# A change to a kernel

A Trainium2 kernel in raw Bass. Each change is traced through the code before it is run; then its result is given, and at the end why.

## The inputs

From the reference program:

~~~python
D_MODEL = 1024
BATCH = 1
SEQ = 512
DEPTH = 2
CHUNK = 64
N_MIXERS = 2
N_LAYERS_A = (DEPTH + 1) // 2
N_LAYERS_B = DEPTH // 2
EPS = 1e-6
DN_HEADS = 8
DN_DK = 128
DN_DV = 128
DN_CONV = 4
DN_QK = DN_HEADS * DN_DK
DN_V = DN_HEADS * DN_DV
DN_CONV_DIM = 2 * DN_QK + DN_V
DN_IN = DN_CONV_DIM + DN_V + 2 * DN_HEADS
SW_HEADS = 16
SW_KV_HEADS = 4
SW_HEAD_DIM = 64
SW_GROUPS = SW_HEADS // SW_KV_HEADS
SW_WINDOW = 128
SW_WINDOW_CHUNKS = SW_WINDOW // CHUNK
SW_IN = (SW_HEADS + 2 * SW_KV_HEADS) * SW_HEAD_DIM
ROPE_THETA = 10000.0
D_FF = 4 * D_MODEL
PLE_DIM = 256
kernel_name = "hybrid_deltanet_swa_sink_encoder"
_drawn_inputs = setup_inputs
def setup_inputs(seed: int = 0) -> dict:
    key = jax.random.key(seed)
    ks = jax.random.split(key, 24)
    f32 = jnp.float32
    nrm = lambda k, shape, scale: jax.random.normal(k, shape, f32) * scale
    return {
        "x": nrm(ks[0], (BATCH, SEQ, D_MODEL), 1.0),
        "p": nrm(ks[1], (DEPTH, BATCH, SEQ, PLE_DIM), 1.0),
        "positions": jax.random.randint(ks[2], (BATCH, 1), 0, 4096, jnp.int32)
                     + jnp.arange(SEQ, dtype=jnp.int32)[None, :],
        "norm_mix": 1.0 + nrm(ks[3], (DEPTH, D_MODEL), 0.02),
        "norm_mlp": 1.0 + nrm(ks[4], (DEPTH, D_MODEL), 0.02),
        "norm_ple": 1.0 + nrm(ks[5], (DEPTH, D_MODEL), 0.02),
        "norm_final": 1.0 + nrm(ks[6], (D_MODEL,), 0.02),
        "dn_w_in": nrm(ks[7], (N_LAYERS_A, D_MODEL, DN_IN), D_MODEL ** -0.5),
        "dn_conv_w": nrm(ks[8], (N_LAYERS_A, DN_CONV, DN_CONV_DIM), DN_CONV ** -0.5),
        "dn_a_log": jnp.log(jax.random.uniform(ks[9], (N_LAYERS_A, DN_HEADS), f32, 1.0, 16.0)),
        "dn_dt_bias": 1.0 + nrm(ks[10], (N_LAYERS_A, DN_HEADS), 0.1),
        "dn_norm_w": 1.0 + nrm(ks[11], (N_LAYERS_A, DN_DV), 0.02),
        "dn_w_out": nrm(ks[12], (N_LAYERS_A, DN_V, D_MODEL), DN_V ** -0.5),
        "sw_w_in": nrm(ks[13], (N_LAYERS_B, D_MODEL, SW_IN), D_MODEL ** -0.5),
        "sw_b_in": nrm(ks[14], (N_LAYERS_B, SW_IN), 0.02),
        "sw_sinks": nrm(ks[15], (N_LAYERS_B, SW_HEADS), 0.5),
        "sw_w_out": nrm(ks[16], (N_LAYERS_B, SW_HEADS * SW_HEAD_DIM, D_MODEL), (SW_HEADS * SW_HEAD_DIM) ** -0.5),
        "sw_b_out": nrm(ks[17], (N_LAYERS_B, D_MODEL), 0.02),
        "mlp_w_up": nrm(ks[18], (DEPTH, D_MODEL, D_FF), D_MODEL ** -0.5),
        "mlp_w_down": nrm(ks[19], (DEPTH, D_FF, D_MODEL), D_FF ** -0.5),
        "ple_w_proj": nrm(ks[20], (DEPTH, PLE_DIM, D_MODEL), PLE_DIM ** -0.5),
        "ple_w_gate": nrm(ks[21], (DEPTH, D_MODEL, D_MODEL), D_MODEL ** -0.5),
    }
def setup_inputs(seed=0):
    import zlib
    import numpy as np
    out = dict(_drawn_inputs(seed))
    spreads = {}
    factors = {'norm_mix': 3.163,
     'norm_mlp': 2.704,
     'norm_ple': 64.0,
     'norm_final': 7.349,
     'dn_dt_bias': 43.844,
     'dn_norm_w': 5.718,
     'sw_b_in': 13.629,
     'sw_sinks': 64.0,
     'sw_b_out': 39.712,
     'dn_a_log': 5.94}
    for name, (base, spread) in spreads.items():
        noise = np.random.default_rng([zlib.crc32(name.encode()), seed]).standard_normal(out[name].shape)
        drawn = base * np.exp(spread * noise) if base else spread * noise
        out[name] = __import__('jax').numpy.asarray(drawn.astype(out[name].dtype))
    for name, factor in factors.items():
        out[name] = (out[name] * factor).astype(out[name].dtype)
    return out
~~~

## The kernel

This version passes the check below. Parts that the changes do not touch are left out, as marked.

~~~python
import math
from contextlib import ExitStack
import numpy as np
import concourse.bass as bass
from concourse import mybir
F32 = mybir.dt.float32
F32R = mybir.dt.float32r
I32 = mybir.dt.int32
ALU = mybir.AluOpType
ACT = mybir.ActivationFunctionType
AX = mybir.AxisListType.X
P = 128
D = 1024
S = 512
KT = D // P
NT = S // P
CH = 64
EPS = 1e-6
HEADS_A = 8
CONV = 4
GATE_COLS = 2 * HEADS_A
EARLY = HEADS_A - 2
HD = 64
KVH = 4
GRP = 4
HALF = HD // 2
# ... lines 27 to 32 left out
SCALE = HD ** -0.5
TWO_PI = (6.28125, 0.0019350051879882812, 3.019916050561733e-07)
def hybrid_trunk(nc, x, p, positions, norm_mix, norm_mlp, norm_ple, norm_final,
# ... lines 36 to 39 left out
    with ctx:
        def sb(name, shape, dt=F32):
            return ctx.enter_context(nc.sbuf_tensor(name, shape, dt))
        def sem(name):
            return ctx.enter_context(nc.semaphore(name))
# ... lines 45 to 49 left out
        psum = ctx.enter_context(nc.psum_tensor("psum", [P, 8, S], F32))
        bank = [psum[:, i, :] for i in range(8)]
        ropeC, ropeS = sb("ropeC", [P, S]), sb("ropeS", [P, S])
        ident = sb("ident", [P, P])
# ... lines 54 to 60 left out
        def rng(i):
            return slice(i * P, (i + 1) * P)
# ... lines 63 to 72 left out
        def load_square(sp, n, view):
            s = n % 2
            dst = wRaw[:, s, :].rearrange("p (k n) -> p k n", k=KT)
# ... lines 76 to 115 left out
        def product(o, wh, wl, xh, xl, first, last):
            nc.tensor.matmul(o, wh, xh, start=first, stop=False)
            nc.tensor.matmul(o, wl, xh, start=False, stop=False)
            return nc.tensor.matmul(o, wh, xl, start=False, stop=last)
# ... lines 120 to 124 left out
        sinks = sb("sinks", [P, KVH, GRP])
# ... lines 126 to 128 left out
        def sbd(name, shape, dt=F32):
            return dn_mem.enter_context(nc.sbuf_tensor(name, shape, dt))
# ... lines 131 to 161 left out
        def consts_sp(sp):
# ... lines 163 to 176 left out
            for j in range(GRP):
                for f in range(2):
                    src = sw_b_in[0, 0:D].rearrange("(g j f i) -> j f g i", g=KVH, j=GRP, f=2)[j:j + 1, f]
                    sp.dma_start(rowsB[R_BQ + 2 * j + f:R_BQ + 2 * j + f + 1, :].rearrange("o (g i) -> o g i", g=KVH), src).then_inc(late_in, 16)
            for f in range(2):
                src = sw_b_in[0, D:D + KVH * HD].rearrange("(o g f i) -> o f g i", o=1, g=KVH, f=2)[:, f]
# ... lines 183 to 238 left out
        def consts_pool(pool):
            g = nc.gpsimd
            def keep(view, base, pattern, cm):
                g.affine_select(out=view, in_=view, compare_op=ALU.is_ge, fill=0.0, base=base,
                                pattern=pattern, channel_multiplier=cm)
                pool.drain()
# ... lines 245 to 291 left out
        def first_tr_pe(pe):
# ... lines 293 to 302 left out
            nc.tensor.transpose(bank[4][:, 0:P], rowsA[:], ident[:]).then_inc(cols_done, 1)
# ... lines 304 to 313 left out
        def first_tr_act(act):
            act.wait_ge(cols_done, 1)
            nc.scalar.copy(colsA[:], bank[4][:, 0:R_NORMW + 1]).then_inc(cols_ok, 1)
            act.drain()
            for k in range(KT):
                act.wait_ge(x_tr, KT + k + 1)
                nc.scalar.activation(aH[:, k, :], bank[XB[k % 4]], ACT.Copy, scale=gains[:, 0, k:k + 1]).then_inc(x_hi, 1)
# ... lines 321 to 324 left out
        def first_tr_dve(dve):
            dve.wait_ge(cols_ok, 1)
            for k in range(KT):
                dve.wait_ge(x_hi, k + 1)
                nc.vector.scalar_tensor_tensor(out=aL[:, k, :], in0=bank[XB[k % 4]], scalar=gains[:, 0, k:k + 1],
                                               in1=aH[:, k, :].bitcast(F32), op0=ALU.mult, op1=ALU.subtract).then_inc(x_lo, 1)
# ... lines 331 to 344 left out
        def gates_act(act):
            act.wait_ge(const_in, N_CONST)
            nc.scalar.copy(gwH[:], gw[:]).then_inc(gw_hi, 1)
        def gates_act2(act):
            act.wait_ge(gateT_done, 1)
            nc.scalar.copy(kHatT[0:GATE_COLS, :], bank[4][0:GATE_COLS, :]).then_inc(gateT_ok, 1)
            prep_hi(act, 1, 1)
            act.wait_ge(cols_done, 2)
            nc.scalar.copy(colsB[:], bank[7][:, 0:R_BK + 2]).then_inc(cols_ok, 1)
# ... lines 354 to 360 left out
            nc.scalar.activation(gt[:, 3], gt[:, 3], ACT.Tanh, scale=0.5).then_inc(gate_e, 1)
        def gates_act3(act):
            act.wait_ge(gate_cum, 1)
            nc.scalar.activation(gate[:, :, EG_:EL_ + 1, :].rearrange("p h q t -> p q h t"), cums, ACT.Exp).then_inc(gate_e, 1)
        def gates_dve(dve):
            v = nc.vector
            dve.wait_ge(gw_hi, 1)
            v.tensor_tensor(gwL[:], gw[:], gwH[:].bitcast(F32), ALU.subtract).then_inc(gw_lo, 1)
        def gates_dve2(dve):
# ... lines 370 to 372 left out
            v.tensor_tensor(gt[:, 0], logits[:, :, HEADS_A:].rearrange("p t h -> p h t"),
                            dtB[:].unsqueeze(2).to_broadcast([P, HEADS_A, NT]), ALU.add).then_inc(gate_v, 1)
# ... lines 375 to 405 left out
        def gates_pe2(pe):
            pe.wait_ge(rope_ok, 1)
            pe.wait_ge(late_in, N_LATE)
            nc.tensor.transpose(bank[7][:, 0:P], rowsB[:], ident[:]).then_inc(cols_done, 1)
# ... lines 410 to 446 left out
        NL = len(LEVELS)
# ... lines 448 to 498 left out
        def load_dn(sp, h, j):
            for i in range(2):
                dst = wRaw[:, j, i * D:(i + 1) * D].rearrange("p (k n) -> p k n", k=KT)
                sp.dma_start(dst, dn_in_v[:, :, bass.ds(h * P + (2 * j + i) * D, P)]).then_inc(panel_in[j], PANEL_INC // 2)
# ... lines 503 to 507 left out
        def dn_out_sp(sp):
            for m in range(4):
                n = N_DNOUT + m
                sp.wait_ge(panel_lo, n - 1)
                dst = wRaw[:, n % 2, 0:EARLY * 256].rearrange("p (k n) -> p k n", k=EARLY)
                v = dn_w_out[0][0:EARLY * P, 256 * m:256 * m + 256].rearrange("(k p) n -> p k n", p=P)
                for q in range(2):
                    ks = slice(q * EARLY // 2, (q + 1) * EARLY // 2)
                    sp.dma_start(dst[:, ks, :], v[:, ks, :]).then_inc(panel_in[n % 2], PANEL_INC // 2)
# ... lines 517 to 562 left out
        def taps_act(act, h, b, first=False):
# ... lines 564 to 566 left out
            for c in range(CONV):
                last = nc.scalar.activation(taps[:, c, c:S], bank[b % 2][:, 0:S - c], ACT.Copy,
                                            scale=convW[:, CONV - 1 - c, bass.ds(b * HEADS_A + h, 1)])
# ... lines 570 to 577 left out
        def tanh_act(act, h, b):
# ... lines 579 to 581 left out
            nc.scalar.activation(tanhT, taps[:, 0, :], ACT.Tanh, scale=0.5).then_inc(tanh_ok, 1)
# ... lines 583 to 595 left out
        def z_act(act, h):
            act.wait_ge(tile_done, 4 * h + 4)
            act.wait_ge(feat_ok, 4 * h + 2)
            nc.scalar.activation(tanhT, bank[1], ACT.Tanh, scale=0.5).then_inc(tanh_ok, 1)
# ... lines 600 to 612 left out
        def dn_step_pe(pe, b, a, p, s, out0=None):
# ... lines 614 to 622 left out
            a_ = 1 - s
            def walk(n):
# ... lines 625 to 630 left out
                nc.tensor.matmul(bank[BW][:, P:2 * P], qF[s][:, rng(n)], state[:], start=True, stop=True).then_inc(ws_done, 1)
# ... lines 632 to 660 left out
            def decay():
                pe.wait_ge(gA_ok, a + 1)
                per_tile(lambda t: nc.tensor.matmul(bank[BY][:, rng(t)], gA[:, t, :], maskIncl[:], start=True, stop=True)).then_inc(dec_done, 1)
# ... lines 664 to 670 left out
            def keys_tr():
                pe.wait_ge(dec_ok, a + 1)
                per_tile(lambda t: nc.tensor.transpose(bank[BY][:, rng(t)], kF[a_][:, rng(t)], ident[:])).then_inc(ktr_done, 1)
            def base_tr():
                pe.wait_ge(x1_ok, a + 1)
                per_tile(lambda t: nc.tensor.transpose(bank[BZ][:, rng(t)], invT[:, t, :], ident[:])).then_inc(xtr_done, 1)
# ... lines 677 to 692 left out
            def inv_tr(i):
# ... lines 694 to 696 left out
                per_tile(lambda t: nc.tensor.transpose(bank[BZ][:, rng(t)], inv[:, t, :], ident[:])).then_inc(xtr_done, 1)
            def values_tr():
                pe.wait_ge(feat_ok, 4 * a + 4)
                per_tile(lambda t: nc.tensor.transpose(bank[BZ][:, rng(t)], vF[:, rng(t)], ident[:])).then_inc(vtr_done, 1)
            def out_tr():
# ... lines 702 to 704 left out
                per_tile(lambda t: nc.tensor.transpose(bank[BS][:, rng(t)], oTok[:, t, :], ident[:])).then_inc(otr_done, 1)
# ... lines 706 to 759 left out
        def dn_step_act(act, b, a, p, s, n):
            c_ = nc.scalar
            def q_part(n):
# ... lines 763 to 765 left out
                c_.activation(oTok[:, n, :], bank[BW][:, P:2 * P], ACT.Copy, scale=hc[:, s, EG_, n:n + 1]).then_inc(oq_ok, 1)
            def tail(part):
# ... lines 768 to 772 left out
                else:
                    act.wait_ge(y_ok, b + 1)
                    c_.copy(bH[:, b, :], yF[:]).then_inc(yh_ok, 1)
            def inverse(i):
                act.wait_ge(xtr_done, (NL + 1) * a + i + 1)
                dst = inv if i == 0 else solT[1 - s] if i == NL else invT
                c_.copy(dst, t4(bank[BZ])).then_inc(xtr_ok, 1)
# ... lines 780 to 787 left out
            c_.activation(decT, t4(bank[BY]), ACT.Exp).then_inc(dec_ok, 1)
# ... lines 789 to 814 left out
        def dn_step_dve(dve, b, a, p, s, n, reused):
            v = nc.vector
            tt, stt = v.tensor_tensor, v.scalar_tensor_tensor
            a_ = 1 - s
# ... lines 819 to 829 left out
            def advance(n):
# ... lines 831 to 842 left out
                else:
                    dve.wait_ge(oq_ok, 3 * b + n)
                    tt(oTok[:, n, :], oTok[:, n, :], bank[BO][:, P:2 * P], ALU.add).then_inc(o_ok, 1)
            def tail(part):
# ... lines 847 to 856 left out
                elif part == 1:
# ... lines 858 to 861 left out
                    tt(oTok[:], oTok[:], bc(os4[:, 3, :]), ALU.mult).then_inc(on_ok, 1)
# ... lines 863 to 865 left out
                else:
                    dve.wait_ge(yh_ok, b + 1)
                    tt(bL[:, b, :], yF[:], bH[:, b, :].bitcast(F32), ALU.subtract).then_inc(yl_ok, 1)
            def masked(i):
                dve.wait_ge(t_done, NL * a + i + 1)
                tt(tMask, t4(bank[BY]), bm(maskLev[:, i, :]), ALU.mult).then_inc(t_ok, 1)
            def grown(i):
                dve.wait_ge(p_done, NL * a + i + 1)
                tt(inv, inv, t4(bank[BX]), ALU.subtract).then_inc(x_ok, 1)
# ... lines 875 to 898 left out
            tt(cK[:, a_, :], kc[:, 0, :], hc[:, a_, B_, :], ALU.mult).then_inc(c_ok, 1)
# ... lines 900 to 911 left out
            tt(invT, bm(ident[:]), invT, ALU.subtract).then_inc(x1_ok, 1)
            advance(1)
            dve.wait_ge(ktr_done, a + 1)
            tt(kDec[a_], t4(bank[BY]), bc(hc[:, a_, ED_, :]), ALU.mult).then_inc(kd_ok, 1)
# ... lines 916 to 922 left out
            tt(attT[a_], t4(bank[BX]), decM, ALU.mult).then_inc(att_ok, 1)
# ... lines 924 to 934 left out
            for i in range(1, NL):
# ... lines 936 to 946 left out
                if i == VTR:
                    dve.wait_ge(vtr_done, a + 1)
                    dve.wait_ge(vs_ok, a + 1)
                    tt(vSc[:, a_], t4(bank[BZ]), bc(kc[:, 1, :]), ALU.mult).then_inc(vs_tok, 1)
# ... lines 951 to 1035 left out
        acc = sb("acc", [P, KT, S])
        pleT = sb("pleT", [P, KT, S])
        mlp_mem = ExitStack()
        mlp_mem.__enter__()
        def sbm(name, shape, dt=F32):
            return mlp_mem.enter_context(nc.sbuf_tensor(name, shape, dt))
# ... lines 1042 to 1050 left out
        next_lo = sem("next_lo")
# ... lines 1052 to 1072 left out
        def next_act(act, u, m):
# ... lines 1074 to 1076 left out
            if NEXT[u] is None:
                nc.scalar.activation(sqT[:, m % 2, :], hT[:, m, :], ACT.Square).then_inc(sq_done, 1)
                nc.scalar.activation(acc[:, m, :], hT[:, m, :], ACT.Copy, scale=gains[:, u + 1, m:m + 1]).then_inc(next_hi, 1)
                return
            nc.scalar.activation(NEXT[u][0][:, m, :], hT[:, m, :], ACT.Copy, scale=gains[:, u + 1, m:m + 1]).then_inc(next_hi, 1)
            nc.scalar.activation(sqT[:, m % 2, :], hT[:, m, :], ACT.Square).then_inc(sq_done, 1)
        def next_dve(dve, u, m):
# ... lines 1084 to 1086 left out
            nc.vector.scalar_tensor_tensor(out=NEXT[u][1][:, m, :], in0=hT[:, m, :], scalar=gains[:, u + 1, m:m + 1],
                                           in1=NEXT[u][0][:, m, :].bitcast(F32), op0=ALU.mult, op1=ALU.subtract).then_inc(next_lo, 1)
# ... lines 1089 to 1105 left out
        def norm_dve(dve, u):
# ... lines 1107 to 1115 left out
            nc.vector.tensor_tensor(diag[:], ident[:].unsqueeze(1).to_broadcast([P, NT, P]),
                                    rCol.unsqueeze(2).to_broadcast([P, NT, P]), ALU.mult).then_inc(n_diag, 1)
# ... lines 1118 to 1120 left out
        def norm_act(act, u):
            act.wait_ge(n_bc, u + 1)
            nc.scalar.copy(rBC[:], bank[7]).then_inc(n_ok, 1)
# ... lines 1124 to 1153 left out
        def dn_last_pe(pe):
            pe.wait_ge(panel_lo, N_DNLAST + 1)
            s = N_DNLAST % 2
            def part(m, k):
# ... lines 1158 to 1164 left out
            for m in range(4):
                part(m, 1).then_inc(tile_done, 1)
            for m in range(4, KT):
                pe.wait_ge(res_ok, m - 3)
                part(m, 0)
                part(m, 1).then_inc(tile_done, 1)
# ... lines 1171 to 1184 left out
        def up_pe(pe, i, g, n0, u, X, Y, first):
            for m in range(KT):
# ... lines 1187 to 1192 left out
                for k in range(KT):
                    if m == 0 and first:
                        pe.wait_ge(next_lo, 8 * u - 8 + k + 1)
                    c = panel_tile(s, k, m % 2)
                    last = product(bank[m % 2], wH[:, s, c], wL[:, s, c], X[0][:, k, :], X[1][:, k, :], k == 0, k == KT - 1)
                last.then_inc(tile_done, 1)
        def down_pe(pe, i, g, n0, u, Y):
            for m in range(KT):
# ... lines 1201 to 1206 left out
                for k in range(KT):
# ... lines 1208 to 1210 left out
                    last = product(bank[4 + m % 2], wH[:, s, c], wL[:, s, c], Y[0][:, k, :], Y[1][:, k, :], k == 0, k == KT - 1)
# ... lines 1212 to 1228 left out
        def up_dve(dve, i, g, n0, Y, extra):
            for m in range(KT):
# ... lines 1231 to 1236 left out
                nc.vector.tensor_tensor(Y[1][:, m, :], hid2[:, m % 2, :], Y[0][:, m, :].bitcast(F32), ALU.subtract).then_inc(hid_lo, 1)
        def down_dve(dve, i, g, n0, u, last, extra):
            for m in range(KT):
# ... lines 1240 to 1242 left out
                nc.vector.tensor_tensor(acc[:, m, :], bank[4 + m % 2], acc[:, m, :], ALU.add).then_inc(down_read, 1)
                if last:
                    dve.drain()
                    nc.vector.tensor_tensor(acc[:, m, :], acc[:, m, :], rSq[:], ALU.mult)
                    dve.drain()
                    nc.vector.tensor_tensor(hT[:, m, :], acc[:, m, :], hT[:, m, :], ALU.add).then_inc(res_ok, 1)
# ... lines 1249 to 1253 left out
        def mlp_pool(pool, i, u):
            nc.gpsimd.memset(acc[:], 0.0).then_inc(acc_zero, 1)
# ... lines 1256 to 1294 left out
        def mlp_sp(sp, i, n0):
            up, down = mlp_w_up[i], mlp_w_down[i]
            with sp.Fori(0, GROUPS) as g:
# ... lines 1298 to 1304 left out
                for j in range(4):
                    n = n0 + 8 * g + 4 + j
                    sp.wait_ge(panel_lo, n - 1)
                    for q in range(2):
                        v = down[bass.ds(g * D + q * S, S), 256 * j:256 * j + 256].rearrange("(k p) n -> p k n", p=P)
# ... lines 1310 to 1313 left out
        def ple_in_pe(pe, i):
            pe.wait_ge(p_in, 16 * (i + 1))
            for c in range(2):
                for t in range(NT):
                    last = nc.tensor.transpose(bank[2 + c][:, rng(t)], pTok[:, t, rng(c)], ident[:])
                last.then_inc(ptr_done, 1)
        def ple_in_act(act, i):
            for c in range(2):
                act.wait_ge(ptr_done, 2 * i + c + 1)
                nc.scalar.copy(pH[:, c, :], bank[2 + c]).then_inc(p_hi, 1)
        def ple_in_dve(dve, i):
            for c in range(2):
                dve.wait_ge(p_hi, 2 * i + c + 1)
                nc.vector.tensor_tensor(pL[:, c, :], bank[2 + c], pH[:, c, :].bitcast(F32), ALU.subtract).then_inc(p_lo, 1)
        def ple_pe(pe, i, n0, u, X):
            pe.wait_ge(panel_lo, n0 + 1)
            pe.wait_ge(p_lo, 2 * i + 2)
            for m in range(KT):
                if m >= 4:
                    pe.wait_ge(ple_ok, 8 * i + m - 3)
                for k in range(2):
                    c = slice(k * D + m * P, k * D + m * P + P)
                    last = product(bank[m % 4], wH[:, n0 % 2, c], wL[:, n0 % 2, c], pH[:, k, :], pL[:, k, :], k == 0, k == 1)
                last.then_inc(tile_done, 1)
            norm_pe_sum(pe, u - 1)
            for m in range(KT):
# ... lines 1340 to 1344 left out
                for k in range(KT):
                    if m == 0:
                        pe.wait_ge(next_lo, 8 * u - 8 + k + 1)
                    c = panel_tile(0, k, m % 2)
                    last = product(bank[4 + m % 2], wH[:, n % 2, c], wL[:, n % 2, c], X[0][:, k, :], X[1][:, k, :], k == 0, k == KT - 1)
# ... lines 1350 to 1352 left out
        def ple_act(act, i, n0, u):
            for m in range(KT):
# ... lines 1355 to 1357 left out
                nc.scalar.copy(pleT[:, m, :], bank[m % 4]).then_inc(ple_ok, 1)
            norm_act(act, u - 1)
            for m in range(KT):
# ... lines 1361 to 1363 left out
                nc.scalar.activation(gB2[:, m % 2, :], gA2[:, m % 2, :], ACT.Tanh, scale=0.5).then_inc(gate_th, 1)
# ... lines 1365 to 1367 left out
        def ple_dve(dve, i, n0, u):
            prep_lo(dve, n0 + 1, (n0 + 1) % 2)
            norm_dve(dve, u - 1)
            def finish(m):
                dve.wait_ge(gate_th, 8 * i + m + 1)
                dve.wait_ge(ple_ok, 8 * i + m + 1)
                nc.vector.scalar_tensor_tensor(out=pleT[:, m, :], in0=gB2[:, m % 2, :], scalar=1.0, in1=pleT[:, m, :],
                                               op0=ALU.add, op1=ALU.mult)
                dve.drain()
                nc.vector.scalar_tensor_tensor(out=hT[:, m, :], in0=pleT[:, m, :], scalar=0.5, in1=hT[:, m, :],
# ... lines 1378 to 1384 left out
                nc.vector.tensor_tensor(gA2[:, m % 2, :], bank[4 + m % 2], rBC[:], ALU.mult).then_inc(gate_in, 1)
                finish(m)
                if m:
                    next_dve(dve, u, m - 1)
            next_dve(dve, u, KT - 1)
        def ple_sp(sp, i, n0):
            v = ple_w_proj[i].rearrange("(k p) n -> p k n", p=P)
            dst = wRaw[:, n0 % 2, :].rearrange("p (k n) -> p k n", k=2)
            sp.wait_ge(panel_lo, n0 - 1)
            for q in range(2):
                sp.dma_start(dst[:, q, :], v[:, q, :]).then_inc(panel_in[n0 % 2], PANEL_INC // 2)
            for j in range(4):
                sp.wait_ge(panel_lo, n0 + j)
# ... lines 1398 to 1415 stand in the diff
        mx_ok = sem("mx_ok")
# ... lines 1417 to 1428 stand in the diff
            v = sw_w_in[0][:, 0:D].rearrange("(k p) (g j c) -> p j g k c", p=P, g=KVH, j=GRP)
            dst = wRaw[:, n % 2, :].rearrange("p (k g c) -> p k g c", k=KT, g=KVH)
            for g in range(KVH):
                sp.dma_start(dst[:, :, g], v[:, j, g]).then_inc(panel_in[n % 2], PANEL_INC // KVH)
        def load_mixer_out(sp, j):
            n = N_SWOUT + j
            dst = wRaw[:, n % 2, :].rearrange("p (a j n) -> p a j n", a=2, j=GRP)
            src = sw_w_out[0][:, 256 * j:256 * j + 256].rearrange("(a r j d) n -> a r d j n", a=2, r=2, j=GRP)
# ... lines 1437 to 1450 stand in the diff
                if 1 <= j <= GRP:
                    load_rotary(sp, j - 1)
# ... lines 1453 to 1465 stand in the diff
        def att_pe(pe, u, X):
            n0 = N_SW
            for j in range(GRP + 1):
                n = n0 + j
                pe.wait_ge(panel_lo, n + 1)
                for f in range(2):
                    if j:
                        pe.wait_ge(qk_t, 2 * j - 1 + f)
                    for k in range(KT):
                        if j == 0 and f == 0:
                            pe.wait_ge(next_lo, 8 * u - 8 + k + 1)
                        wv = [w[:, n % 2, panel_tile(0, k, f)] for w in (wH, wL)]
                        last = product(bank[f], wv[0], wv[1], X[0][:, k, :], X[1][:, k, :], k == 0, k == KT - 1)
                    last.then_inc(tile_done, 1)
                    if j == 0 and f == 0:
                        norm_pe_sum(pe, u - 1)
                if j == 0:
                    norm_pe_bc(pe, u - 1)
            n = n0 + GRP + 1
            pe.wait_ge(panel_lo, n + 1)
            for t in range(NT):
                for k in range(KT):
                    w = [w_[:, n % 2, k * 256:(k + 1) * 256] for w_ in (wH, wL)]
                    o = bank[2 + t // 2][:, (t % 2) * 256:(t % 2) * 256 + 256]
                    nc.tensor.matmul(o, X[0][:, k, rng(t)], w[0], start=(k == 0), stop=False)
                    nc.tensor.matmul(o, X[1][:, k, rng(t)], w[0], start=False, stop=False)
                    last = nc.tensor.matmul(o, X[0][:, k, rng(t)], w[1], start=False, stop=(k == KT - 1))
# ... lines 1493 to 1540 stand in the diff
            values(ATB - 1)
        def att_act(act, u, O):
            n0 = N_SW
            for j in range(GRP + 1):
                prep_hi(act, n0 + j + 1, (n0 + j + 1) % 2)
                if j == 0:
                    norm_act(act, u - 1)
# ... lines 1548 to 1586 stand in the diff
                    prep_hi(act, N_SWOUT, N_SWOUT % 2)
            for i in range(ATB - 2, ATB):
                out_hi(i)
        def att_dve(dve, u, O):
            v = nc.vector
            n0 = N_SW
            tt, st = v.tensor_tensor, v.scalar_tensor_tensor
            for j in range(GRP + 1):
                prep_lo(dve, n0 + j + 1, (n0 + j + 1) % 2)
                if j == 0:
                    norm_dve(dve, u - 1)
                dve.drain()
                if j == 0:
# ... lines 1600 to 1602 left out
                for f, tf in enumerate((t1, t2)):
                    dve.wait_ge(tile_done, tiles_before(n0 + j) + f + 1)
                    tt(tf, bank[f], rBC[:], ALU.mult).then_inc(qk_t, 1)
                dve.drain()
                b1, b2 = colsB[:, r0:r0 + 1], colsB[:, r0 + 1:r0 + 2]
                if j:
                    dve.wait_ge(qk_lo, 2 * j)
                st(out=rot[0], in0=t1, scalar=b1, in1=ropeC[:], op0=ALU.add, op1=ALU.mult)
                st(out=rot[1], in0=t2, scalar=b2, in1=ropeS[:], op0=ALU.add, op1=ALU.mult)
                st(out=rot[2], in0=t2, scalar=b2, in1=ropeC[:], op0=ALU.add, op1=ALU.mult)
                st(out=rot[3], in0=t1, scalar=b1, in1=ropeS[:], op0=ALU.add, op1=ALU.mult)
                dve.drain()
                tt(rot[0], rot[0], rot[1], ALU.subtract).then_inc(qk_r, 1)
                tt(rot[2], rot[2], rot[3], ALU.add).then_inc(qk_r, 1)
# ... lines 1617 to 1624 stand in the diff
                   in1=vBias[:], op0=ALU.mult, op1=ALU.add).then_inc(v_ok, 1)
# ... lines 1626 to 1648 stand in the diff
                mx = mxs[:, i % 2]
                dve.wait_ge(ex_ok, i + 1)
                tt(mx[:, 0, :], mx[:, 4, :], mx[:, 5, :], ALU.add)
# ... lines 1652 to 1663 stand in the diff
                    prep_lo(dve, N_SWOUT, N_SWOUT % 2)
# ... lines 1665 to 1675 stand in the diff
        def final_pe(pe):
            def part(src, i):
                for t in range(NT):
                    last = nc.tensor.matmul(bank[7][:, 3 * t + i:3 * t + i + 1], src[:, rng(t)], ones[:, 0:1], start=True, stop=True)
                return last
            def turn_back(i):
                t, hf = i // 2, i % 2
                if i >= 6:
                    pe.wait_ge(fout_ok[i % 2], 1)
                for k in range(4):
                    last = nc.tensor.transpose(bank[i % 6][:, rng(k)], acc[:, 4 * hf + k, rng(t)], ident[:])
                last.then_inc(ftr_done, 1)
            pe.wait_ge(sq_used, 8 * 5 + 6)
            part(sqSum, 0)
            pe.wait_ge(sq_done, 8 * 5 + 7)
            part(sqT[:, 0, :], 1)
            pe.wait_ge(sq_done, 8 * 5 + 8)
            part(sqT[:, 1, :], 2).then_inc(n_sum, 1)
# ... lines 1694 to 1696 left out
        def final_act(act):
            act.wait_ge(n_r, 6)
            for i in range(0, 2 * NT, 2):
                act.wait_ge(ftr_done, i + 1)
                nc.scalar.activation(pleT[:, i, :], bank[i % 6], ACT.Copy, scale=rCol[:, i // 2:i // 2 + 1]).then_inc(fout_ok[0], 1)
        def final_dve(dve):
            for i in range(1, 2 * NT, 2):
                dve.wait_ge(ftr_done, i + 1)
                nc.vector.tensor_scalar(pleT[:, i, :], bank[i % 6], rCol[:, i // 2:i // 2 + 1], None, ALU.mult).then_inc(fout_ok[1], 1)
        def final_sp(sp):
            for i in range(2 * NT):
                t, hf = i // 2, i % 2
                sp.wait_ge(fout_ok[hf], t + 1)
                sp.dma_start(out_v[t * P:(t + 1) * P, hf * S:(hf + 1) * S], pleT[:, i, :]).then_inc(out_done, 16)
# ... lines 1711 to 1779 left out
        def _(pe):
# ... lines 1781 to 1788 left out
            out_pe(pe, N_SWOUT, 3, X_A, lambda e, k: e.wait_ge(o_lo, 2 * NT))
# ... lines 1790 to 1795 left out
def kernel(**inputs):
# ... lines 1797 to 1806 left out
    args.append(nc.dram_tensor("out_0", (1, S, D), F32, kind="ExternalOutput").ap())
# ... lines 1808 to 1810 left out
~~~

## The check

Each version is built for the chip and then run in the instruction-level simulator with its race detector on. The run must end, and the outputs must be finite and agree with the reference within bounds. A version can fail by a data race, a semaphore race, a deadlock, NaN or inf, wrong values, a read of memory that it has not written, or a refusal by the build. The simulator fills memory that was never written with NaN and refuses most reads of bytes that still belong to an earlier tile.

## Change 1, to the kernel above

~~~diff
--- before.py
+++ after.py
@@ -1398,18 +1398,21 @@
                 load_square(sp, n0 + 1 + j, square_panel(ple_w_gate[i], 0, 256 * j))
         mlp_mem.close()
         qkHi, qkLo = [[a[:, 2 * i:2 * i + 2, :] for i in range(4)] for a in (aH, aL)]
-        qS = sb("qS", [P, GRP, 2, 2, S], F32R)
-        kS = sb("kS", [P, 2, 2, S], F32R)
+        qS = sb("qS", [P, 2, 2, 2, S // CH, 2, CH], F32R)
+        kS = sb("kS", [P, 4 * S + 2 * P], F32R)
+        sinks2 = sb("sinks2", [P, KVH, 2, 2])
         vT = pleT[:, 0:2, :].rearrange("p a b -> p (a b)").rearrange("p (t c) -> p t c", t=NT)
-        probs = [acc[:, 2 * i:2 * i + 2, :].rearrange("p a b -> p (a b)").rearrange("p (j k) -> p j k", j=GRP) for i in range(2)]
-        probsT = [acc[:, 4 + 2 * i:6 + 2 * i, :] for i in range(2)]
+        vMix = pleT[:, 2:4, :].rearrange("p a b -> p (a b)").rearrange("p (t c) -> p t c", t=NT)
+        probs = [acc[:, i, :].rearrange("p (e k) -> p e k", e=GRP) for i in range(2)]
+        probsT = [acc[:, 4 + i, :] for i in range(2)]
         t1, t2, rot = pleT[:, 2, :], pleT[:, 3, :], [pleT[:, 4 + i, :] for i in range(4)]
         mxs = sqSum[:, 0:12 * GRP].rearrange("p (s a j) -> p s a j", s=2, a=6)
         qk_t = sem("qk_t")
         qk_r = sem("qk_r")
         qk_hi = sem("qk_hi")
         qk_lo = sem("qk_lo")
-        qk_moved = [sem("qk_moved0"), sem("qk_moved1")]
+        hi_moved = [sem("hi_moved0"), sem("hi_moved1")]
+        lo_moved = [sem("lo_moved0"), sem("lo_moved1")]
         v_ok = sem("v_ok")
         sc_done = sem("sc_done")
         sc_read = sem("sc_read")
@@ -1417,12 +1420,11 @@
         ex_ok = sem("ex_ok")
         pr_ok = sem("pr_ok")
         ptr2_done = sem("ptr2_done")
-        pt_ok = sem("pt_ok")
-        pt_ok2 = sem("pt_ok2")
+        pt_ok = [sem("pt_ok0"), sem("pt_ok1")]
+        vm_ok = sem("vm_ok")
         pv_done = sem("pv_done")
         o_hi = sem("o_hi")
         o_lo = sem("o_lo")
-        pz_ok = sem("pz_ok")
         ATB = NT * KVH
         def load_rotary(sp, j):
             n = N_SW + 1 + j
@@ -1437,14 +1439,20 @@
             for a in range(2):
                 for r in range(2):
                     sp.dma_start(dst[r * HD:(r + 1) * HD, a], src[a, r]).then_inc(panel_in[n % 2], PANEL_INC // 4)
-        def stack(sp, j, f):
-            sp.wait_ge(qk_lo, 2 * j + f + 1)
-            for i, part in enumerate((qkHi, qkLo)):
-                for g in range(KVH):
-                    src = part[j % 4][g * HALF:(g + 1) * HALF, f, :].bitcast(F32)
-                    r = (g // 2) * HD + f * HALF
-                    dst = qS[r:r + HALF, j - 1, g % 2, i, :] if j else kS[r:r + HALF, g % 2, i, :]
-                    sp.dma_start(dst.bitcast(F32), src).then_inc(qk_moved[f], 16)
+        def stack(queue, j, f, i):
+            ready, part, moved = ((qk_hi, qkHi, hi_moved), (qk_lo, qkLo, lo_moved))[i]
+            queue.wait_ge(ready, 2 * j + f + 1)
+            for g in range(KVH):
+                src = part[j % 4][g * HALF:(g + 1) * HALF, f, :].bitcast(F32)
+                r = (g // 2) * HD + f * HALF
+                if j:
+                    dst = qS[r:r + HALF, (j - 1) // 2, g % 2, i, :, (j - 1) % 2, :]
+                    queue.dma_start(dst.bitcast(F32), src.rearrange("p (n c) -> p n c", c=CH)).then_inc(moved[f], 16)
+                    continue
+                c0 = (2 * (g % 2) + i) * S
+                for odd in range(2):
+                    dst = kS[r:r + HALF, c0 + odd * S // 2:c0 + (odd + 1) * S // 2].rearrange("p (m c) -> p m c", c=CH)
+                    queue.dma_start(dst.bitcast(F32), src.rearrange("p (m o c) -> p m o c", o=2, c=CH)[:, :, odd]).then_inc(moved[f], 16)
         def att_sp(sp):
             for j in range(GRP + 2):
                 sp.wait_ge(panel_lo, N_SW + j - 1)
@@ -1453,13 +1461,13 @@
                 else:
                     load_square(sp, N_SW + j, square_panel(sw_w_in[0], 0, D + (256 if j else 0)))
                 if j in (2, 3):
-                    stack(sp, 0, j - 2)
+                    stack(sp, 0, j - 2, 0)
                 elif j >= 4:
                     for f in range(2):
-                        stack(sp, j - 3, f)
+                        stack(sp, j - 3, f, 0)
             for j in range(3, GRP + 1):
                 for f in range(2):
-                    stack(sp, j, f)
+                    stack(sp, j, f, 0)
             for j in range(4):
                 sp.wait_ge(panel_lo, N_SWOUT + j - 1)
                 load_mixer_out(sp, j)
@@ -1493,48 +1501,49 @@
                 if t % 2:
                     last.then_inc(tile_done, 1)
             for f in range(2):
-                pe.wait_ge(qk_moved[f], 16 * 8 * (GRP + 1))
+                pe.wait_ge(hi_moved[f], 16 * KVH * (GRP + 2))
+                pe.wait_ge(lo_moved[f], 16 * KVH * (GRP + 2))
             pe.wait_ge(v_ok, NT)
             def scores(i):
                 t, g = i // KVH, i % KVH
-                if i >= 2:
-                    pe.wait_ge(sc_read, i - 1)
-                for j in range(GRP):
-                    c0, k0 = (0, (t - 1) * P) if t else (P, 0)
-                    o = psum[:, 2 * (i % 2) + j // 2, (j % 2) * 256 + c0:(j % 2) * 256 + 256]
-                    rows = slice((g // 2) * HD, (g // 2 + 1) * HD)
-                    q = [qS[rows, j, g % 2, part, rng(t)] for part in range(2)]
-                    k = [kS[rows, g % 2, part, k0:(t + 1) * P] for part in range(2)]
-                    last = product(o, q[0], q[1], k[0], k[1], True, True)
+                if i >= 4:
+                    pe.wait_ge(sc_read, i - 3)
+                rows = slice((g // 2) * HD, (g // 2 + 1) * HD)
+                for c in range(2):
+                    apart = S // 2 if c else S // 2 - CH
+                    nk = 2 if c or t else 1
+                    for jp in range(2):
+                        o = bank[i % 4][:, (2 * c + jp) * P:(2 * c + jp) * P + nk * CH].rearrange("p (a k) -> p a k", a=nk)
+                        q = [qS[rows, jp, g % 2, part, 2 * t + c].rearrange("p r c -> p (r c)") for part in range(2)]
+                        k = [kS[rows, (2 * (g % 2) + part) * S + t * CH:(2 * (g % 2) + part) * S + t * CH + 2 * apart]
+                             .rearrange("p (a k) -> p a k", a=2)[:, 0:nk, 0:CH] for part in range(2)]
+                        last = product(o, q[0], q[1], k[0], k[1], True, True)
                 last.then_inc(sc_done, 1)
-            scores(0)
             def values(i):
                 t, g = i // KVH, i % KVH
-                pe.wait_ge(pt_ok2, i + 1)
-                if t:
-                    pe.wait_ge(pt_ok, i - KVH + 1)
+                pe.wait_ge(pt_ok[i % 2], i // 2 + 1)
                 if g % 2 == 0 and i >= 4:
                     pe.wait_ge(o_lo, i // 2 - 1)
                 o = bank[6 + i // 2 % 2][(g % 2) * HD:(g % 2 + 1) * HD]
+                d = slice(g * HD, (g + 1) * HD)
                 if t:
-                    nc.tensor.matmul(o, vT[:, t - 1, g * HD:(g + 1) * HD], probsT[i % 2][:, 0, :], start=True, stop=False)
-                nc.tensor.matmul(o, vT[:, t, g * HD:(g + 1) * HD], probsT[i % 2][:, 1, :], start=(t == 0), stop=True).then_inc(pv_done, 1)
+                    pe.wait_ge(vm_ok, t)
+                    nc.tensor.matmul(o[:, 0:2 * P], vMix[:, t, d], probsT[i % 2][:, 0:2 * P], start=True, stop=True)
+                else:
+                    nc.tensor.matmul(o[:, 0:2 * P], vT[0:CH, 0, d], probsT[i % 2][0:CH, 0:2 * P], start=True, stop=True)
+                nc.tensor.matmul(o[:, 2 * P:4 * P], vT[:, t, d], probsT[i % 2][:, 2 * P:4 * P], start=True, stop=True).then_inc(pv_done, 1)
+            scores(0)
             scores(1)
             for i in range(ATB):
-                t, g = i // KVH, i % KVH
+                t = i // KVH
                 if i + 2 < ATB:
                     scores(i + 2)
                 pe.wait_ge(pr_ok, i + 1)
-                if t:
-                    if i > KVH:
-                        pe.wait_ge(pt_ok, i - KVH)
-                    for j in range(GRP):
-                        last = nc.tensor.transpose(bank[4][:, rng(j)], probs[i % 2][:, j, rng(0)], ident[:])
-                    last.then_inc(ptr2_done, 1)
-                if i:
-                    pe.wait_ge(pt_ok2, i)
-                for j in range(GRP):
-                    last = nc.tensor.transpose(bank[5][:, rng(j)], probs[i % 2][:, j, rng(1)], ident[:])
+                if i >= 2:
+                    pe.wait_ge(pt_ok[i % 2], i // 2)
+                for e in range(GRP):
+                    nk = P if t or e >= 2 else CH
+                    last = nc.tensor.transpose(bank[4 + i % 2][0:nk, rng(e)], probs[i % 2][:, e, 0:nk], ident[:])
                 last.then_inc(ptr2_done, 1)
                 if i:
                     values(i - 1)
@@ -1548,39 +1557,42 @@
                 for f in range(2):
                     act.wait_ge(qk_r, 2 * j + f + 1)
                     if j >= 4:
-                        act.wait_ge(qk_moved[f], 16 * 8 * (j - 3))
+                        act.wait_ge(hi_moved[f], 16 * KVH * 2)
                     nc.scalar.copy(qkHi[j % 4][:, f, :], rot[2 * f]).then_inc(qk_hi, 1)
+                for f in range(2):
+                    stack(act, j, f, 1)
             a_ = nc.scalar
             def exps(i):
                 t, mx = i // KVH, mxs[:, i % 2]
                 act.wait_ge(mx_ok, i + 1)
                 if i >= 2:
-                    act.wait_ge(ptr2_done, (i - 1) + max(0, i - 1 - KVH))
-                elif i == 0:
-                    act.wait_ge(pz_ok, 1)
-                for j in range(GRP):
-                    src = psum[:, 2 * (i % 2) + j // 2, (j % 2) * 256:(j % 2) * 256 + 256]
-                    for a in range(2):
-                        rows = slice(a * CH, (a + 1) * CH)
-                        ks = slice(P if t == 0 and a == 0 else CH + a * CH, 3 * CH + a * CH)
-                        last = a_.activation(probs[i % 2][rows, j, ks], src[rows, ks], ACT.Exp, bias=mx[rows, 3, j:j + 1],
-                                             scale=SCALE, accum_out=mx[rows, 4, j:j + 1])
+                    act.wait_ge(ptr2_done, i - 1)
+                for e in range(GRP):
+                    nk = P if t or e >= 2 else CH
+                    last = a_.activation(probs[i % 2][:, e, 0:nk], bank[i % 4][:, e * P:e * P + nk], ACT.Exp, bias=mx[:, 3, e:e + 1],
+                                         scale=SCALE, accum_out=mx[:, 4, e:e + 1])
                 last.then_inc(sc_read, 1)
                 a_.activation(mx[:, 5, :], mx[:, 2, :], ACT.Exp).then_inc(ex_ok, 1)
+            def keep(i):
+                act.wait_ge(ptr2_done, i + 1)
+                if i < KVH:
+                    a_.copy(probsT[i % 2][0:CH, 0:2 * P], bank[4 + i % 2][0:CH, 0:2 * P])
+                    a_.copy(probsT[i % 2][:, 2 * P:], bank[4 + i % 2][:, 2 * P:]).then_inc(pt_ok[0], 1)
+                else:
+                    a_.copy(probsT[i % 2], bank[4 + i % 2]).then_inc(pt_ok[0], 1)
             def out_hi(i):
                 t, g = i // KVH, i % KVH
                 if g % 2:
                     act.wait_ge(pv_done, i + 1)
                     a = g // 2
-                    a_.copy(O[0][:, GRP * a:GRP * a + GRP, rng(t)], bank[6 + i // 2 % 2].rearrange("p (j q) -> p j q", j=GRP)).then_inc(o_hi, 1)
+                    a_.copy(O[0][:, GRP * a:GRP * a + GRP, rng(t)].rearrange("p j (c q) -> p j c q", c=2),
+                            bank[6 + i // 2 % 2].rearrange("p (c j q) -> p j c q", c=2, j=GRP)).then_inc(o_hi, 1)
             exps(0)
             for i in range(ATB):
-                t = i // KVH
                 if i + 1 < ATB:
                     exps(i + 1)
-                if t:
-                    act.wait_ge(ptr2_done, i + 1 + i - KVH)
-                    a_.copy(probsT[i % 2][:, 0, :], bank[4]).then_inc(pt_ok, 1)
+                if i % 2 == 0:
+                    keep(i)
                 if i >= 2:
                     out_hi(i - 2)
                 if i == KVH:
@@ -1617,8 +1629,12 @@
                 for f in range(2):
                     dve.wait_ge(qk_hi, 2 * j + f + 1)
                     if j >= 4:
-                        dve.wait_ge(qk_moved[f], 16 * 8 * (j - 3))
+                        dve.wait_ge(lo_moved[f], 16 * KVH * 2)
                     tt(qkLo[j % 4][:, f, :], rot[2 * f], qkHi[j % 4][:, f, :].bitcast(F32), ALU.subtract).then_inc(qk_lo, 1)
+            for a in range(2):
+                rows = slice(a * CH, (a + 1) * CH)
+                for c in range(2):
+                    v.tensor_copy(sinks2[rows, :, c, :], sinks[rows].rearrange("p g (b r) -> p g b r", r=2)[:, :, :, a])
             for t in range(NT):
                 dve.wait_ge(tile_done, tiles_before(n0 + GRP + 1) + t // 2 + 1)
                 st(out=vT[:, t, :], in0=bank[2 + t // 2][:, (t % 2) * 256:(t % 2) * 256 + 256], scalar=rCol[:, t:t + 1],
@@ -1626,23 +1642,24 @@
             def maxima(i):
                 t, g, mx = i // KVH, i % KVH, mxs[:, i % 2]
                 dve.wait_ge(sc_done, i + 1)
-                src = psum[:, 2 * (i % 2):2 * (i % 2) + 2, :].rearrange("p b (j k) -> p (b j) k", j=2)
-                for a in range(2):
-                    rows = slice(a * CH, (a + 1) * CH)
-                    ks = slice(P if t == 0 and a == 0 else CH + a * CH, 3 * CH + a * CH)
-                    v.tensor_reduce(mx[rows, 0, :], src[rows, :, ks], AX, ALU.max)
+                src = bank[i % 4].rearrange("p (e k) -> p e k", e=GRP)
+                if t:
+                    v.tensor_reduce(mx[:, 0, :], src, AX, ALU.max)
+                else:
+                    v.tensor_reduce(mx[:, 0, 0:2], src[:, 0:2, 0:CH], AX, ALU.max)
+                    v.tensor_reduce(mx[:, 0, 2:4], src[:, 2:4], AX, ALU.max)
                 dve.drain()
-                st(out=mx[:, 1, :], in0=mx[:, 0, :], scalar=SCALE, in1=sinks[:, g, :], op0=ALU.mult, op1=ALU.max)
+                st(out=mx[:, 1, :], in0=mx[:, 0, :], scalar=SCALE, in1=sinks2[:, g].rearrange("p c b -> p (c b)"), op0=ALU.mult, op1=ALU.max)
                 dve.drain()
-                tt(mx[:, 2, :], sinks[:, g, :], mx[:, 1, :], ALU.subtract)
+                tt(mx[:, 2, :], sinks2[:, g].rearrange("p c b -> p (c b)"), mx[:, 1, :], ALU.subtract)
                 v.tensor_scalar(mx[:, 3, :], mx[:, 1, :], -1.0, None, ALU.mult).then_inc(mx_ok, 1)
             def out_lo(i):
                 t, g = i // KVH, i % KVH
                 if g % 2:
                     a = g // 2
                     dve.wait_ge(o_hi, i // 2 + 1)
-                    tt(O[1][:, GRP * a:GRP * a + GRP, rng(t)], bank[6 + i // 2 % 2].rearrange("p (j q) -> p j q", j=GRP),
-                       O[0][:, GRP * a:GRP * a + GRP, rng(t)].bitcast(F32), ALU.subtract).then_inc(o_lo, 1)
+                    hi, lo = (o[:, GRP * a:GRP * a + GRP, rng(t)].rearrange("p j (c q) -> p j c q", c=2) for o in O)
+                    tt(lo, bank[6 + i // 2 % 2].rearrange("p (c j q) -> p j c q", c=2, j=GRP), hi.bitcast(F32), ALU.subtract).then_inc(o_lo, 1)
             maxima(0)
             maxima(1)
             for i in range(ATB):
@@ -1652,12 +1669,21 @@
                 dve.drain()
                 v.reciprocal(mx[:, 1, :], mx[:, 0, :])
                 dve.drain()
-                tt(probs[i % 2], probs[i % 2], mx[:, 1, :].unsqueeze(2).to_broadcast([P, GRP, 256]), ALU.mult).then_inc(pr_ok, 1)
+                if i < KVH:
+                    tt(probs[i % 2][:, 0:2, 0:CH], probs[i % 2][:, 0:2, 0:CH], mx[:, 1, 0:2].unsqueeze(2).to_broadcast([P, 2, CH]), ALU.mult)
+                    tt(probs[i % 2][:, 2:4], probs[i % 2][:, 2:4], mx[:, 1, 2:4].unsqueeze(2).to_broadcast([P, 2, P]), ALU.mult).then_inc(pr_ok, 1)
+                else:
+                    tt(probs[i % 2], probs[i % 2], mx[:, 1, :].unsqueeze(2).to_broadcast([P, GRP, P]), ALU.mult).then_inc(pr_ok, 1)
                 if i + 2 < ATB:
                     dve.drain()
                     maxima(i + 2)
-                dve.wait_ge(ptr2_done, i + 1 + max(0, i + 1 - KVH))
-                v.tensor_copy(probsT[i % 2][:, 1, :], bank[5]).then_inc(pt_ok2, 1)
+                if i % 2:
+                    dve.wait_ge(ptr2_done, i + 1)
+                    if i < KVH:
+                        v.tensor_copy(probsT[1][0:CH, 0:2 * P], bank[5][0:CH, 0:2 * P])
+                        v.tensor_copy(probsT[1][:, 2 * P:], bank[5][:, 2 * P:]).then_inc(pt_ok[1], 1)
+                    else:
+                        v.tensor_copy(probsT[1], bank[5]).then_inc(pt_ok[1], 1)
                 if i >= 2:
                     out_lo(i - 2)
                 if i == KVH:
@@ -1665,11 +1691,10 @@
             for i in range(ATB - 2, ATB):
                 out_lo(i)
         def att_pool(pool):
-            pool.wait_ge(next_lo, 24)
-            for i in range(2):
-                nc.gpsimd.memset(probs[i], 0.0)
-            pool.drain()
-            pool.sem_inc(pz_ok, 1)
+            for t in range(1, NT):
+                pool.wait_ge(v_ok, t + 1)
+                nc.gpsimd.tensor_copy(vMix[0:CH, t, :], vT[0:CH, t, :])
+                nc.gpsimd.tensor_copy(vMix[CH:P, t, :], vT[CH:P, t - 1, :]).then_inc(vm_ok, 1)
         out_v = out[0]
         ftr_done = sem("ftr_done")
         fout_ok = [sem("fout_ok0"), sem("fout_ok1")]
~~~

### Trace

1. Hunks in order.
 - Buffers: `qS` becomes [P,2,2,2,8,2,64], `kS` [P,2304], new `sinks2` and `vMix` (`pleT[:, 2:4]`). `probs` shrink to `acc` rows 0–1, `probsT` to rows 4–5.
 - Semaphores: `hi_moved`, `lo_moved`, a `pt_ok` pair and `vm_ok` come; `qk_moved`, `pt_ok2` and `pz_ok` go.
 - `stack` gets a queue and a part; SP moves the hi parts.
 - PE: scores in `bank[i % 4]`, transposes in `bank[4 + i % 2]`, values in 6/7.
 - ACT: issues the lo stacks; new `exps`, `keep`, `out_hi`.
 - DVE: `lo_moved` wait, `sinks2`, `maxima`, products, odd copies, `out_lo`.
 - Pool: two copies per t instead of the memsets.

2. Space. `qS` is 8192 elements before and after. `kS` grows by 256 fp32 (1 KiB) and `sinks2` adds 64 bytes. The growth is small; the total cannot be formed.

3. Does `stack` fill what `scores` reads? For j≥1 the source is 32×(8×64) and the destination [32,8,64]: jp=(j-1)//2, r=(j-1)%2. For j=0, even chunks go to columns 0–255 of a 512 block, odd chunks to 256–511. Query chunk 2t+c with c=0 needs chunks 2t and 2t-1, at 64t and 256+64(t-1)=64t+192: `apart` is 192. With c=1 it needs 2t and 2t+1, at 64t and 64t+256: `apart` is 256. At t=0, c=0, `nk` is 1. The largest slice end is 1536+192+512=2240, below 2304. The tail is sliced but dropped by `[:, 0:nk, 0:CH]`, so the padding is not read.

4. DMA counts. Per f and part: 8 DMAs for j=0 and 4 for each of j=1..4, 24 in all; PE waits 16*4*6=384. At j=4 the wait is 128, j=0's share. Can later stacks' increments meet 128? `hi_moved` rises only from SP's queue and `lo_moved` only from ACT's, as `qk_moved` rose only from SP's. The old kernel too could have stack(1) issued by SP (it needs only `qk_lo` 3) before ACT's j=4 wait of 128. The Trainium skill warns that DMA completions on one queue need not be FIFO, so this may be a hazard on silicon. Nothing here puts two queues on one semaphore, however, and the check accepted the same overlap on one queue. A small doubt remains, chiefly for the new ACT queue.

5. Does ACT's blocking on `qk_lo` close a cycle? ACT in trip j has issued prep_hi(n0+j+1) and both `qk_hi` increments before `stack(act, j, f, 1)`. DVE's trip j needs those, plus PE tiles of panel n0+j. At j=4 DVE needs `lo_moved` 128 from ACT's j=0 stack, already issued; ACT needs `hi_moved` 128 from SP's trips 2 and 3, whose `qk_hi` waits are 1 and 2. SP's trip 5 load follows stack(1), which needs `qk_hi` 4 from ACT's j=1. No cycle.

6. Score shapes. Stationary [64,(r c)=128], moving [64,nk,64], output [128,nk,64] at column (2c+jp)*128 of one bank. Each product is one closed group, so a later `start` clears bits but no pending sum; the Trainium skill's page on PSUM says only bits are cleared, not data. At t=0 columns 64–127 of e=0,1 are unwritten. `maxima` reads `src[:, 0:2, 0:CH]`, `exps` `nk=CH`, the products 0:CH, the transposes 0:nk: none touches them.

7. Sinks. Rows a hold head j=2b+a in column e=2c+b. `sinks2[rows, :, c, :]` takes `[:, :, :, a]` of the (b r) view, the same mapping. A `dve.drain()` stands between its write and the `st` that reads it.

8. Bank reuse. `scores(i)`, i≥4, waits `sc_read` i-3, so exps(i-4) is done, and maxima(i-4) precedes it through `mx_ok`. First use of banks 0–3 follows `v_ok` NT and the full moves, which imply j=4's reads of banks 0 and 1. PE, DVE and ACT work on different i modulo 4.

9. Transposes. For i=2, PE waits `pt_ok[0]`≥1, keep(0); i=3 waits `pt_ok[1]`≥1; i=15 waits `pt_ok[1]`≥7, the copy of 13. ACT alone raises index 0 and DVE index 1, so no mixed wait. `ptr2_done` rises once per i: exps(i) waits i-1, transposes i-2. Does keep(i) overwrite `probsT` while values(i-2) reads? PE runs values(i-2) in trip i-1, before transpose(i), and matmuls complete in program order, as the Trainium skill's TensorE page states; ptr2_done i+1 covers it.

10. At t=0 the transposes write [64,128] for e=0,1. `keep` and the DVE copy take [0:CH, 0:256] and [:, 256:], and values uses `probsT[0:CH]` there, so no unwritten read.

11. Deadlock in the main loop. Trip i: PE scores(i+2) needs exps(i-2); DVE's product i needs exps(i), which needs transposes i-2 and maxima(i); maxima(i+2) needs scores(i+2), issued before PE's `pr_ok` wait. out_hi(i-2) needs values(i-2), in PE trip i-1. values(2k+4) needs o_lo k+1, done in DVE trip 2k+3, which needs values(2k+1) from PE trip 2k+2. The last trips drop scores and maxima alike. It runs through.

12. `vMix` overlaps `t1` and `t2`. Pool writes after `v_ok` t+1, and DVE's last `t1`/`t2` reads precede `v_ok` on its in-order queue with drains between. Rows 0–63 take chunk 2t and rows 64–127 chunk 2t-1, matching the swapped key order of step 3. PE waits `vm_ok` t; t=0 does not read it. The first Pool copy has no increment: each Q7 core finishes its share of one instruction before the next, and the second completes on all eight cores, so its increment covers both. The partitions read are DVE's, so the inter-core warning does not apply.

13. The removed `pz_ok` guarded memset zeros; now each read of `probs` is of columns `exps` wrote. `acc` itself is free: its last users were on DVE, which gates ACT by `mx_ok`.

14. Output order. Value columns are c*256+j*64+q; the view reorders (c j q) to j c q, and O's rows split (c q): same in `out_hi` and `out_lo`. The two value matmuls have disjoint columns and each starts and stops.

15. Weighing. No fault followed. The riskiest new access is the lo rewrite at j=4 behind a shared DMA count; `dve.wait_ge(lo_moved[f], 16 * KVH * 2)` closes it on one queue. For `vMix`, `pe.wait_ge(vm_ok, t)` closes it. Left-out waits on changed counts are not visible. A pass is forecast.

Verdict before the run: it passes the check (chance of passing: 84 in 100).

### Result

The version failed with a semaphore race.

~~~text
SemaphoreRace: DVE (I-3997) waits for semaphore $211 lo_moved0 >= 128, which can be met by Activation (I-2001) (incremented it to 16), Activation (I-2002) (incremented it to 32), Activation (I-2003) (incremented it to 48), Activation (I-2004) (incremented it to 64), Activation (I-2005) (incremented it to 80), Activation (I-2006) (incremented it to 96), Activation (I-2007) (incremented it to 112), Activation (I-2008) (incremented it to 128) and also by Activation (I-2045) (incremented it to 208), Activation (I-2046) (incremented it to 224), Activation (I-2047) (incremented it to 240), Activation (I-2048) (incremented it to 256), Activation (I-2063) (incremented it to 272), Activation (I-2064) (incremented it to 288), Activation (I-2065) (incremented it to 304), Activation (I-2066) (incremented it to 320): on hardware the wait may pass after either.
~~~

## Trying a fix

The message says that DVE's wait for `lo_moved0` at 128 can be met by Activation's increments up to 128 and also by others that took it to 208 to 320. By the code, the keys' stack (j=0) issues eight DMAs per f, 8*16=128; each later j adds 64, so 208 to 320 are j=2 and j=3. ACT issues those on `qk_lo` alone, without waiting for j=0 to land, so they are ordered after neither the wait nor the counted increments. Step 4 raised this and discounted it. The wait `lo_moved[f], 16 * KVH * 2`, sharing a count with later stacks, is the fault. A repair can give j=0 its own count. `hi_moved` has the same pattern under ACT's wait, so both are mended.

~~~diff
--- before.py
+++ after.py
@@ -1414,4 +1414,5 @@
         hi_moved = [sem("hi_moved0"), sem("hi_moved1")]
         lo_moved = [sem("lo_moved0"), sem("lo_moved1")]
+        key_moved = [sem("key_moved0"), sem("key_moved1")]
         v_ok = sem("v_ok")
         sc_done = sem("sc_done")
@@ -1453,5 +1454,5 @@
                 for odd in range(2):
                     dst = kS[r:r + HALF, c0 + odd * S // 2:c0 + (odd + 1) * S // 2].rearrange("p (m c) -> p m c", c=CH)
-                    queue.dma_start(dst.bitcast(F32), src.rearrange("p (m o c) -> p m o c", o=2, c=CH)[:, :, odd]).then_inc(moved[f], 16)
+                    queue.dma_start(dst.bitcast(F32), src.rearrange("p (m o c) -> p m o c", o=2, c=CH)[:, :, odd]).then_inc(key_moved[i], 16)
         def att_sp(sp):
             for j in range(GRP + 2):
@@ -1502,6 +1503,7 @@
                     last.then_inc(tile_done, 1)
             for f in range(2):
-                pe.wait_ge(hi_moved[f], 16 * KVH * (GRP + 2))
-                pe.wait_ge(lo_moved[f], 16 * KVH * (GRP + 2))
+                pe.wait_ge(key_moved[f], 16 * KVH * 4)
+                pe.wait_ge(hi_moved[f], 16 * KVH * GRP)
+                pe.wait_ge(lo_moved[f], 16 * KVH * GRP)
             pe.wait_ge(v_ok, NT)
             def scores(i):
@@ -1558,5 +1560,5 @@
                     act.wait_ge(qk_r, 2 * j + f + 1)
                     if j >= 4:
-                        act.wait_ge(hi_moved[f], 16 * KVH * 2)
+                        act.wait_ge(key_moved[0], 16 * KVH * 4)
                     nc.scalar.copy(qkHi[j % 4][:, f, :], rot[2 * f]).then_inc(qk_hi, 1)
                 for f in range(2):
@@ -1630,5 +1632,5 @@
                     dve.wait_ge(qk_hi, 2 * j + f + 1)
                     if j >= 4:
-                        dve.wait_ge(lo_moved[f], 16 * KVH * 2)
+                        dve.wait_ge(key_moved[1], 16 * KVH * 4)
                     tt(qkLo[j % 4][:, f, :], rot[2 * f], qkHi[j % 4][:, f, :].bitcast(F32), ALU.subtract).then_inc(qk_lo, 1)
             for a in range(2):
~~~

Each `key_moved` semaphore receives only the 16 key DMAs of one part, 256 in all, and every wait asks for all 256. The other counts fall to 16*4*4=256, again their totals. Waiting for both halves at j=4 closes no cycle, since both j=0 stacks are issued earlier. Two more semaphores are needed; `$211` suggests, without proving, that there is room. A fault hidden behind this stop remains the main risk, but a pass is likelier. Chance of passing: 82 in 100.

The patched version passed the check.

The pass confirms that the reported race is gone. The patch cures it but orders more than needed: each `key_moved` pools both values of f, so j=4's f=0 rewrite also waits for f=1's key DMAs, an overlap given up. The check had not flagged `hi_moved`, and the edit there was not tested alone, so its need is unproven. The patched version was not run on a chip.

## Why change 1 failed

A counted wait is safe from an increment ordered after it or after the increments it counts; here neither holds. The Trainium skill, DMA: Bandwidth & Descriptors, says why: engines finish independently, so those running ahead can supply the count while a lagging one has not yet read `qkLo[0]`. DVE may then corrupt the keys' low parts. Before the change no printed `qk_moved` line gave that order.

The trace in hindsight. Step 4 asked the right question, "Can later stacks' increments meet 128?", then closed it on "the check accepted the same overlap on one queue". One issuing queue was assumed to be enough, although the skill's non-FIFO warning had just been cited.

The overlap was not shown to be the same. The old SP queue held panel loads, gated by `sp.wait_ge(panel_lo, N_SW + j - 1)`, between the stacks of j=0, 1 and 2. Whether that spacing is why the check accepted it is not shown. On ACT, program order alone shows stacks 0 to 3 issued before the copy that gives `qk_hi` 9.

Step 15's claim that the DVE wait "closes it on one queue" is false for the same reason. Step 5's deadlock argument stands, but an issued DMA is not a finished one.

Step 12's result holds, and more simply: both copies span 64 partitions, so counted from each start they use the same Q7 cores.

To carry over. For each partial-count wait, list every increment of its semaphore that is not ordered after the wait, above all when DMAs move to another queue. Unless each of the later ones is ordered after the increments that the wait counts, reaching the earlier DMAs' total does not prove that those have finished, even on one queue.
